# A change to a kernel

A Trainium2 kernel in Tile. Each change is traced through the code before it is run; then its result is given, and at the end why.

## The inputs

From the reference program:

~~~python
D_MODEL = 1024
BATCH = 1
SEQ = 128
DEPTH = 2
DEC_BATCH = 1
DEC_SEQ = 1024
PAST_LEN = 128
GRID_W = 64
N_ATT = (DEPTH + 1) // 2
N_CONV = DEPTH // 2
H_DIFF = 4
DH_DIFF = 64
DIFF_QK = H_DIFF * 2 * DH_DIFF
DIFF_V = H_DIFF * 2 * DH_DIFF
H_MLA = 8
Q_LORA = 256
KV_LORA = 128
QK_NOPE = 64
QK_ROPE = 32
V_MLA = 64
ATT_IN = 2 * DIFF_QK + DIFF_V + Q_LORA + KV_LORA + QK_ROPE
ATT_SPLITS = [DIFF_QK, 2 * DIFF_QK, 2 * DIFF_QK + DIFF_V, 2 * DIFF_QK + DIFF_V + Q_LORA,
              2 * DIFF_QK + DIFF_V + Q_LORA + KV_LORA]
ATT_OUT = DIFF_V + H_MLA * V_MLA
CONV_CH = 512
CONV_WIDTH = 31
POOL_CH = 512
POOL_WINDOWS = (2, 4, 8, 16)
POOL_GROUPS = len(POOL_WINDOWS)
POOL_GC = POOL_CH // POOL_GROUPS
CONV_IN = 2 * CONV_CH + POOL_CH
CONV_OUT = CONV_CH + POOL_CH
D_FF = 4 * D_MODEL
ROPE_BASE = 10000.0
Q_BLOCK = 128
NORM_EPS = 1e-5
DEEPNORM_ALPHA = (2 * DEPTH) ** 0.25
DEEPNORM_BETA = (8 * DEPTH) ** -0.25
kernel_name = 'hybrid_diffattn_mla_conformer_pool_dit'
~~~

The reference program's inputs, by name, type and shape:

~~~text
x_prompt: float32 [1, 128, 1024]
x_sample: float32 [1, 1024, 1024]
cache_diff_k: float32 [1, 1, 128, 4, 128]
cache_diff_v: float32 [1, 1, 128, 4, 128]
cache_mla_ckv: float32 [1, 1, 128, 128]
cache_mla_krope: float32 [1, 1, 128, 32]
c: float32 [1, 1024]
c_ctx: float32 [1024]
w_ada: float32 [2, 1024, 6144]
b_ada: float32 [2, 6144]
ln_mix_g: float32 [2, 1024]
ln_mix_b: float32 [2, 1024]
ln_mlp_g: float32 [2, 1024]
ln_mlp_b: float32 [2, 1024]
w_mlp_in: float32 [2, 1024, 4096]
w_mlp_out: float32 [2, 4096, 1024]
w_att_in: float32 [1, 1024, 1952]
w_uq: float32 [1, 256, 768]
w_ukv: float32 [1, 128, 1024]
q_norm_g: float32 [1, 256]
kv_norm_g: float32 [1, 128]
lam_q1: float32 [1, 64]
lam_k1: float32 [1, 64]
lam_q2: float32 [1, 64]
lam_k2: float32 [1, 64]
diff_norm_g: float32 [1, 128]
w_att_out: float32 [1, 1024, 1024]
w_conv_in: float32 [1, 1024, 1536]
conv_w: float32 [1, 31, 512]
conv_b: float32 [1, 512]
conv_norm_g: float32 [1, 512]
conv_norm_b: float32 [1, 512]
w_pool: float32 [1, 4, 128, 128]
pool_scale: float32 [1, 512]
w_conv_out: float32 [1, 1024, 1024]
~~~

## The kernel

This version passes the check below. Parts that the changes do not touch are left out, as marked.

~~~python
import math
from contextlib import ExitStack, contextmanager
import numpy as np
import concourse.bass as bass
import concourse.tile as tile
from concourse import mybir
from concourse.masks import make_identity
from concourse._compat import with_exitstack
F32 = mybir.dt.float32
F32R = mybir.dt.float32r
AF = mybir.ActivationFunctionType
ALU = mybir.AluOpType
AX = mybir.AxisListType
PSUM = bass.MemoryType.PSUM
P = 128
D = 1024
KD = D // P
# ... lines 18 to 25 left out
HD = 4
HM = 8
NK = 9
CW = 31
PADL = 15
POOLW = (2, 4, 8, 16)
def rope_table():
    def ang(pos, half):
        inv = np.float32(10000.0) ** (-np.arange(half, dtype=np.float32) / np.float32(half))
        return (pos.astype(np.float32)[:, None] * inv.astype(np.float32)[None, :]).astype(np.float32)
    t = np.arange(SEQ_S)
    row, col = t // 64, t % 64
    outs = []
    for half in (16, 8):
        r, c = ang(row, half).astype(np.float64), ang(col, half).astype(np.float64)
        outs.append(np.concatenate([np.cos(r), np.cos(r), np.cos(c), np.cos(c)], 1))
        outs.append(np.concatenate([-np.sin(r), np.sin(r), -np.sin(c), np.sin(c)], 1))
    return np.concatenate(outs, 1).astype(np.float32)
def pool_table():
    out = np.zeros((4, 4, 8), np.float32)
    for g, w in enumerate(POOLW):
        for e, (n, t0) in enumerate(((SEQ_S, 0), (SEQ_S, SEQ_S - 8), (P, 0), (P, P - 8))):
            t = np.arange(t0, t0 + 8)
            lo = np.maximum(t - w // 2, 0)
# ... lines 50 to 56 stand in the diff
    PE, ACT, DVE, POOL, SP = nc.tensor, nc.scalar, nc.vector, nc.gpsimd, nc.sync
    ST = {"a": ACT, "p": POOL, "s": SP}[CFG["st"]]
    LD = {"a": ACT, "p": POOL, "s": SP}[CFG["ld"]]
    dbg = dbg or {}
    def hi(eng, out, src):
        if eng == "a":
            ACT.copy(out, src)
        elif eng == "p":
            POOL.tensor_scalar(out, src, 1.0, 0.0, op0=ALU.mult, op1=ALU.add)
        else:
            DVE.tensor_copy(out, src)
    def lo(eng, out, src, h):
        e = POOL if eng == "p" else DVE
        e.tensor_tensor(out=out, in0=src, in1=h.bitcast(F32), op=ALU.subtract)
    def mm3(ps, l, r, start, stop):
        PE.matmul(ps, l[0], r[0], start=start, stop=False)
        PE.matmul(ps, l[0], r[1], start=False, stop=False)
        PE.matmul(ps, l[1], r[0], start=False, stop=stop)
    def dram(name, shape):
        return tc.dram_tile(shape, F32, name=name)
    class Pipe:
        def __init__(self):
            self.gens = []
        def add(self, g, skip=0):
            if next(g, self) is not self:
                self.gens.append([g, skip])
        def step(self):
            left = []
            for it in self.gens:
                if it[1] > 0:
                    it[1] -= 1
                elif next(it[0], self) is self:
                    continue
# ... lines 90 to 94 left out
    def run_all(g):
        for _ in g:
            pass
    class Order:
# ... lines 99 to 101 left out
        def __init__(self, bufs, rings={}):
            self.free = dict(bufs)
            self.rings = {r: dict(slots=[True] * n, next=0) for r, n in rings.items()}
            self.ops = []
        def slots(self, b):
# ... lines 107 to 109 left out
            return name, r, [(r["next"] + i) % size for i in range(min(n, size))], (r["next"] + n) % size
# ... lines 111 to 120 left out
        def take(self, op):
            for b in op["take"]:
                if b in self.free:
                    self.free[b] -= 1
                else:
                    name, r, op[b if isinstance(b, str) else b[0]], r["next"] = self.slots(b)
# ... lines 127 to 135 left out
        def add(self, eng, ns, fn, deps=(), take=(), give=(), prio=None):
# ... lines 137 to 144 left out
        def emit(self, spare=None):
# ... lines 146 to 150 left out
            while left:
# ... lines 152 to 156 left out
                for e, ops in todo.items():
                    if until[e] > now:
                        later.append(until[e])
                        continue
                    for op in ops[: self.AHEAD]:
                        at = self.ready(op)
                        if at is None:
                            continue
                        if at > now:
                            later.append(at)
                            continue
                        if any(b in short for b in op["take"]) or not self.has(op):
                            short.update(op["take"])
                            continue
# ... lines 171 to 173 left out
                    else:
                        op = spare and spare(e, now)
                        if not op:
                            continue
# ... lines 178 to 184 left out
                assert left == 0 or later and now < 10 ** 6, "no step can go on"
# ... lines 186 to 192 left out
    const = ctx.enter_context(tc.tile_pool(name="const", bufs=1))
    big = ctx.enter_context(tc.tile_pool(name="big", bufs=6))
    rawp = ctx.enter_context(tc.tile_pool(name="rawp", bufs=2))
    def raw_tile(name):
        return rawp.tile([P, 1024], F32, tag="raw", name=name)
    def phase(es, side):
        def mk(nm, b, **k):
            if "space" not in k:
                k["side"] = side
            return es.enter_context(tc.tile_pool(name=nm, bufs=b, reuse_waits="tile", **k))
        return mk
    wcount = [0]
    def load_w(src, pool, mid=None, engs=("a", "v"), name="w"):
        n = wcount[0]
        wcount[0] += 1
        raw = raw_tile(f"raw{n}")
        dst = raw if mid is None else raw.rearrange("p (m n) -> p m n", m=mid)
        SP.dma_start(out=dst, in_=src)
        w = pool.tile([P, 2, 1024], F32R, tag="w", name=f"{name}{n}")
        hi(engs[0], w[:, 0], raw)
        lo(engs[1], w[:, 1], raw, w[:, 0])
        return w
    ident = const.tile([P, P], F32, name="ident")
    make_identity(nc, ident)
# ... lines 217 to 221 left out
    convw = const.tile([P, 4, CW], F32, name="convw")
    cs = const.tile([P, KD, 2], F32, name="cs")
    pick = const.tile([P, 2, 2], F32R, name="pick")
    mods = {}
    for l in range(2):
        for s in (0, 1, 3, 4):
            mods[l, s] = const.tile([P, 2, KD], F32, name=f"mod{l}{s}")
    lam = const.tile([P, 1], F32, name="lam")
    gate_d = {(l, s): dram(f"gate{l}{s}", [2, D]) for l in range(2) for s in (2, 5)}
    xres_d = dram("xres", [NT, P, D])
    COL = {}
    def setup_cond(sp, pst):
        rows = sp.tile([16, P], F32, name="crow")
        for i, name in enumerate(("c", "c_ctx")):
            src = a[name]
            src = src if len(src.shape) == 1 else src.rearrange("x n -> (x n)")
            SP.dma_start(out=rows[8 * i : 8 * i + 8, :], in_=src.rearrange("(r p) -> r p", p=P))
        ps = pst.tile([P, 512], F32, tag="t", name="pscrow")
        PE.transpose(ps[:, :16], rows, ident[:16, :16])
        ACT.activation(cs, ps[:, :16].rearrange("p (c k) -> p k c", c=2), AF.Silu)
        pk = sp.tile([P, 2, 2], F32, name="pk")
        DVE.memset(pk, 0.0)
        for c in range(2):
            DVE.memset(pk[:, c, c : c + 1], 1.0)
# ... lines 246 to 253 stand in the diff
            r = 0
            for name, n in ls:
                src = a[name]
                src = src if len(src.shape) == 1 else src.rearrange("x n -> (x n)")
                SP.dma_start(out=rows[r : r + n, :], in_=src.rearrange("(r p) -> r p", p=P))
                COL[name] = (i, r)
                r += n
                yield
            ps = pst.tile([P, 512], F32, tag="t", name=f"psrow{i}")
            PE.transpose(ps[:, :r], rows[:r, :], ident[:r, :r])
            DVE.tensor_copy(vecs[:, i, :r], ps[:, :r])
        cw = sp.tile([P, 512], F32, name="cw")
        SP.dma_start(out=cw[:CW, :], in_=a["conv_w"][0])
        ps = pst.tile([P, 512], F32, tag="t", name="pscw")
        for i in range(4):
            PE.transpose(ps[:, i * P : i * P + CW], cw[:CW, i * P : (i + 1) * P], ident[:CW, :CW])
        DVE.tensor_copy(convw, ps.rearrange("p (g n) -> p g n", g=4)[:, :, :CW])
        yield
        lq = sp.tile([P, 4, 64], F32, name="lq")
        for j, n in enumerate(("lam_q1", "lam_k1", "lam_q2", "lam_k2")):
            SP.dma_start(out=lq[:, j, :], in_=a[n][0].partition_broadcast(P))
            yield
        lpr = sp.tile([P, 2, 64], F32, name="lpr")
        DVE.tensor_tensor(out=lpr, in0=lq[:, 0::2, :], in1=lq[:, 1::2, :], op=ALU.mult)
        ls = sp.tile([P, 2], F32, name="ls")
        DVE.tensor_reduce(out=ls, in_=lpr, axis=AX.X, op=ALU.add)
        le = sp.tile([P, 2], F32, name="le")
        ACT.activation(le, ls, AF.Exp)
        DVE.tensor_tensor(out=lam, in0=le[:, 0:1], in1=le[:, 1:2], op=ALU.subtract)
        DVE.tensor_scalar(lam, lam, float(LAM_INIT), None, op0=ALU.add)
    def vec(name, k=0, n=1):
        i, r = COL[name]
        return vecs[:, i, r + k : r + k + n]
    gm = {}
    def ada(l, s, h, sp, psm, pst, engs, raws=None, rb=3, ab_=1, between=None):
        c0 = s * D + h * 512
        def raw_half(name):
            return raws.tile([P, 1024], F32, tag="raw", bufs=rb, name=name) if raws else raw_tile(name)
        on_pe = [k for k in range(KD) if engs[2 * k % len(engs)] == "t"]
        off_pe = [k for k in range(KD) if k not in on_pe]
        if on_pe:
            ps = psm[0].tile([P, 512], F32, tag=psm[1], name=f"ada{l}{s}{h}")
        if off_pe:
            acc = sp.tile([P, 2, 512], F32, tag="w", bufs=ab_, name=f"acc{l}{s}{h}")
        for k2 in range(4):
            i = wcount[0]
            wcount[0] += 1
            raw = raw_half(f"raw{i}")
            SP.dma_start(out=raw.rearrange("p (m n) -> p m n", m=2),
                         in_=a["w_ada"][l, k2 * 256 : (k2 + 1) * 256, c0 : c0 + 512].rearrange("(m p) n -> p m n", p=P))
            for _ in range(CFG["bt"]) if between else ():
                next(between, None)
            for m in range(2):
                k = 2 * k2 + m
                rv = raw[:, m * 512 : (m + 1) * 512]
                if k in on_pe:
                    PE.matmul(ps[:2, :], cs[:, k, :], rv, start=k == on_pe[0], stop=k == on_pe[-1] and not off_pe)
                    continue
                for c in range(2):
                    w, e = cs[:, k, c : c + 1], engs[(2 * k + c) % len(engs)]
                    if k == off_pe[0]:
                        (POOL if e == "p" else DVE).tensor_scalar(acc[:, c], rv, w, 0.0, op0=ALU.mult, op1=ALU.add)
                    elif e == "v":
                        DVE.scalar_tensor_tensor(out=acc[:, c], in0=rv, scalar=w, in1=acc[:, c], op0=ALU.mult, op1=ALU.add)
                    else:
                        t = sp.tile([P, 512], F32, tag="am", bufs=ab_, name=f"at{l}{s}{h}{k}{c}")
                        if e == "a":
                            ACT.activation(t, rv, AF.Copy, scale=w)
                        else:
                            POOL.tensor_scalar(t, rv, w, 0.0, op0=ALU.mult, op1=ALU.add)
                        POOL.tensor_tensor(out=acc[:, c], in0=acc[:, c], in1=t, op=ALU.add)
        yield
        if not on_pe:
            ps = psm[0].tile([P, 512], F32, tag=psm[1], name=f"ada{l}{s}{h}")
        for c in range(2) if off_pe else ():
            parts = raw_half(f"ap{l}{s}{h}{c}").rearrange("p (i n) -> p i n", i=2).bitcast(F32R)
            hi("a", parts[:, 0], acc[:, c])
            lo(CFG["qe"][2], parts[:, 1], acc[:, c], parts[:, 0])
            for i in range(2):
                PE.matmul(ps[:2, :], pick[:, c, :], parts[:, i], start=c == 0 and i == 0 and not on_pe, stop=c == 1 and i == 1)
        am = sp.tile([P, 512], F32, tag="am", bufs=ab_, name=f"am{l}{s}{h}")[:2]
        hi(CFG["qe"][3], am, ps[:2, :])
        yield
        pt = pst[0].tile([P, 512], F32, tag=pst[1], name=f"adat{l}{s}{h}")
        for k in range(4):
            PE.transpose(pt[:, k * 2 : k * 2 + 2], am[:, k * P : (k + 1) * P], ident[:2, :2])
        if (l, s) not in mods and (l, s) not in gm:
            gm[l, s] = sp.tile([P, 2, KD], F32, tag="gm", name=f"gm{l}{s}")
        mt = mods.get((l, s), gm.get((l, s)))
        b = vec("b_ada", l * 48 + s * KD + 4 * h, 4).unsqueeze(1).broadcast_to([P, 2, 4])
        DVE.tensor_tensor(out=mt[:, :, 4 * h : 4 * h + 4], in0=pt[:, :8].rearrange("p (k c) -> p c k", k=4), in1=b, op=ALU.add)
        if (l, s) in gate_d and h == 1:
            pg = pst[0].tile([P, 512], F32, tag=pst[1], name=f"gt{l}{s}")
            PE.transpose(pg[:16, :P], mt.rearrange("p c k -> p (c k)"), ident)
# ... lines 348 to 353 stand in the diff
        B = const.tile([P, 2, KD], F32, name=f"B{key}")
        DVE.tensor_scalar(A, mods[l, s_sc], 1.0, None, op0=ALU.add)
        if ln is None:
            B = mods[l, s_sh]
        else:
            g = vec(ln[0], ln[2] * KD, KD).unsqueeze(1).broadcast_to([P, 2, KD])
            b = vec(ln[1], ln[2] * KD, KD).unsqueeze(1).broadcast_to([P, 2, KD])
            DVE.tensor_tensor(out=B, in0=A, in1=b, op=ALU.mult)
            DVE.tensor_tensor(out=B, in0=B, in1=mods[l, s_sh], op=ALU.add)
            DVE.tensor_tensor(out=A, in0=A, in1=g, op=ALU.mult)
        ab[key] = (A, B)
    def make_xm(key, n, src, tmp, pst, engs=("p", "v"), xb=3):
        A, B = ab[key]
        xh = big.tile([P, KD, 384], F32R, tag="big", name=f"xh_{key}{n}")
        xl = big.tile([P, KD, 384], F32R, tag="big", name=f"xl_{key}{n}")
        segs = [(0, 384, 0)] if n < 2 else [(0, 256, 0), (256, 384, 1)]
        for k in range(KD):
            ps = pst.tile([P, 512], F32, tag="t", name=f"xt_{key}{n}{k}")
            for j in range(3):
                PE.transpose(ps[:, j * P : (j + 1) * P], src[3 * n + j][:, k * P : (k + 1) * P], ident)
            t = tmp.tile([P, 384], F32, tag="xt", bufs=xb, name=f"xm_{key}{n}{k}")
            for s0, s1, c in segs:
                ACT.activation(t[:, s0:s1], ps[:, s0:s1], AF.Identity, scale=A[:, c, k : k + 1], bias=B[:, c, k : k + 1])
            hi(engs[0], xh[:, k, :], t)
            lo(engs[1], xl[:, k, :], t, xh[:, k, :])
# ... lines 379 to 383 left out
        st = sp.tile([P, 2, 6], F32, tag="bst", name=f"bst{i}")
# ... lines 385 to 392 left out
    def norm_tile(r, sp, i, on_act=False):
# ... lines 394 to 400 left out
    def load_bc(dst, src_row):
        SP.dma_start(out=dst, in_=src_row.partition_broadcast(P))
# ... lines 403 to 421 left out
    def rope(out, src, tab, nh, d, t, tmp, tag, lo_eng="p"):
# ... lines 423 to 425 left out
        cos = tab[:, t, 0, :].unsqueeze(1).broadcast_to([P, nh, d])
        DVE.tensor_tensor(out=t1, in0=src, in1=cos, op=ALU.mult)
# ... lines 428 to 430 left out
        for f in range(2):
            DVE.tensor_tensor(out=tv[:, :, :, f, :], in0=sv[:, :, :, 1 - f, :],
                              in1=sin[:, :, f, :].unsqueeze(1).broadcast_to([P, nh, 2, h]), op=ALU.mult)
        POOL.tensor_tensor(out=out, in0=t1, in1=t2, op=ALU.add)
    def load_section(wpl, c0, n, raws=None, engs=("a", "v")):
        out = []
        for k2 in range(4):
            i = wcount[0]
            wcount[0] += 1
            raw = raws.tile([P, 1024], F32, tag="raw", bufs=8, name=f"raw{i}") if raws else raw_tile(f"raw{i}")
            rv = raw.rearrange("p (m n) -> p m n", m=2)[:, :, :n]
            SP.dma_start(out=rv, in_=a["w_att_in"][0][k2 * 256 : (k2 + 1) * 256, c0 : c0 + n].rearrange("(m p) n -> p m n", p=P))
            for m in range(2):
                w = wpl.tile([P, 2, 512], F32R, tag="w", name=f"wa{i}{m}")
                hi(engs[0], w[:, 0, :n], rv[:, m])
                lo(engs[1], w[:, 1, :n], rv[:, m], w[:, 0, :n])
                out.append(w)
        return out
    def att_in_phase(x, es, wpl, ws):
        with es:
# ... lines 451 to 455 left out
            late = phase(first, "left")("ai_late", 1)
            psm = pool("ai_psm", 2, space=PSUM)
# ... lines 458 to 464 left out
            SP.dma_start(out=tab64, in_=rt[:, :, 0:128].rearrange("p t (c n) -> p t c n", c=2))
            SP.dma_start(out=tab32, in_=rt[:, :, 128:192].rearrange("p t (c n) -> p t c n", c=2))
            wuq = late.tile([P, 2, 2, 768], F32R, name="wuq")
            for k in range(2):
                raw = tmp.tile([P, 1024], F32, tag="qs", name=f"rawuq{k}")
                SP.dma_start(out=raw[:, :768], in_=a["w_uq"][0, k * P : (k + 1) * P, :])
                hi("a", wuq[:, 0, k, :], raw[:, :768])
                lo("v", wuq[:, 1, k, :], raw[:, :768], wuq[:, 0, k, :])
            wkv = late.tile([P, 2, 2, 512], F32R, name="wkv")
            raw = raw_tile("rawukv")
            SP.dma_start(out=raw, in_=a["w_ukv"][0])
            rv = raw.rearrange("p (h two e) -> p two h e", two=2, e=64)
            for j in range(2):
                hv = wkv[:, 0, j, :].rearrange("p (h e) -> p h e", e=64)
                ACT.copy(hv, rv[:, j])
                DVE.tensor_tensor(out=wkv[:, 1, j, :].rearrange("p (h e) -> p h e", e=64), in0=rv[:, j],
# ... lines 481 to 483 left out
            load_bc(kvg_bc, a["kv_norm_g"][0])
            def tok_cols(t):
                return t * P if t < NS else TOK
            def mla_v(t, slot):
                c0 = {**{i: i * P for i in range(NS)}, "ctx": SEQ_S, "prompt": TOK}[slot]
                ps = psu.tile([P, 512], F32, tag="mm", name=f"mv{slot}")
                mm3(ps, [ckvT[:, i, c0 : c0 + P] for i in range(2)], [wkv[:, i, 1, :] for i in range(2)], True, True)
                if slot == "prompt":
                    vmp = tmp.tile([P, 512], F32, tag="stg", bufs=CFG["stg"], name="vmp")
# ... lines 493 to 505 left out
            SP.dma_start(out=cc, in_=a["cache_mla_ckv"][0, 0])
            ck = tmp.tile([P, 512], F32, tag="stg", bufs=CFG["stg"], name="ck")
            SP.dma_start(out=ck, in_=a["cache_diff_k"][0, 0].rearrange("t h d -> t (h d)"))
            cv = tmp.tile([P, 512], F32, tag="stg", bufs=CFG["stg"], name="cv")
            SP.dma_start(out=cv, in_=a["cache_diff_v"][0, 0].rearrange("t h d -> t (h d)"))
            ps = pst.tile([P, 512], F32, tag="t", name="pscc")
            PE.transpose(ps[:, :P], cc, ident)
            evac2(ps[:, :P], ckvT[:, 0, SEQ_S:TOK], ckvT[:, 1, SEQ_S:TOK])
            ps = pst.tile([P, 512], F32, tag="t", name="psck")
            for h in range(HD):
                PE.transpose(ps[:, h * P : (h + 1) * P], ck[:, h * P : (h + 1) * P], ident)
            kc = tmp.tile([P, 512], F32, tag="stg", bufs=CFG["stg"], name="kc")
# ... lines 518 to 528 left out
            SP.dma_start(out=kp0[:, 64:96], in_=a["cache_mla_krope"][0, 0])
            ps = pst.tile([P, 512], F32, tag="t", name="pskp")
            PE.transpose(ps[:, :P], kp0, ident)
            kp_out(ps[64:, :P], SEQ_S)
            kpp = late.tile([P, P], F32, name="kpp")
            def project(ws, t, n, name):
                ps = (psu if name == "sec_q" and t % 2 else psm).tile([P, 512], F32, tag="mm", name=f"{name}{t}")
                for k in range(KD):
                    mm3(ps[:, :n], xop(x, t, k), [ws[k][:, i, :n] for i in range(2)], k == 0, k == KD - 1)
                return ps
            def sec_a(t, ps):
# ... lines 540 to 551 left out
                if t < NS:
                    kpv = tmp.tile([P, 32], F32, tag="kpv", name=f"kpv{t}")
                    DVE.tensor_copy(kpv, ps[:, 384:416])
                    rope(an[:, 480:512].unsqueeze(1), kpv.unsqueeze(1), tab32, 1, 32, t, tmp, "kp")
# ... lines 556 to 562 left out
                pt = pst.tile([P, 512], F32, tag="t", name=f"sat{t}")
                for j in range(4):
                    PE.transpose(pt[:, j * P : (j + 1) * P], an[:, j * P : (j + 1) * P], ident)
                cq = early.tile([P, 2, 256], F32R, tag="cq", bufs=1, name=f"cq{t}")
                for j in range(2):
                    g = vec("q_norm_g", j)
                    pv = pt[:, j * P : (j + 1) * P]
# ... lines 570 to 574 left out
                g = vec("kv_norm_g")
                ch = ckvT[:, 0, c0 : c0 + P]
                ACT.activation(ch, pt[:, 256:384], AF.Copy, scale=g)
                DVE.scalar_tensor_tensor(out=ckvT[:, 1, c0 : c0 + P], in0=pt[:, 256:384], scalar=g, in1=ch.bitcast(F32),
                                         op0=ALU.mult, op1=ALU.subtract)
                if t < NS:
                    kp_out(pt[64:, 384:512], c0)
                else:
                    DVE.tensor_copy(kpp[64:, :], pt[64:, 384:512])
                yield
                qs = tmp.tile([P, HM, P], F32, tag="qs", name=f"qs{t}")
                for hf in range(2):
                    pq = psu.tile([P, 512], F32, tag="mm", name=f"uq{t}{hf}")
                    for k in range(2):
                        mm3(pq[:, :384], [cq[:, i, k * P : (k + 1) * P] for i in range(2)],
                            [wuq[:, i, k, hf * 384 : (hf + 1) * 384] for i in range(2)], k == 0, k == 1)
                    ACT.activation(qs[:, hf * 4 : hf * 4 + 4, 0:96], pq[:, :384].rearrange("p (h e) -> p h e", h=4), AF.Copy, scale=-(96 ** -0.5))
# ... lines 592 to 597 left out
                for hf in range(2):
                    pq = pst.tile([P, 512], F32, tag="t", name=f"qmt{t}{hf}")
                    for h in range(4):
                        PE.transpose(pq[:, h * P : (h + 1) * P], qs[:, hf * 4 + h, :], ident)
                    if t < NS:
                        st = tmp.tile([P, 4, 2, P], F32R, tag="stgv", name=f"qms{t}{hf}")
                        evac2(pq.rearrange("p (h n) -> p h n", h=4), st[:, :, 0, :], st[:, :, 1, :])
                        for i in range(2):
                            ST.dma_start(out=qm_d[:, hf * 4 : hf * 4 + 4, i, t * P : (t + 1) * P], in_=st[:, :, i, :].bitcast(F32))
                    else:
                        st = tmp.tile([P, 512], F32, tag="stg", bufs=CFG["stg"], name=f"qmp{hf}")
                        ACT.copy(st, pq)
# ... lines 610 to 623 left out
            def tr_out(st, dst, t, nm):
                n = st.shape[1]
                for g in range(n // 4):
                    pt = pst.tile([P, 512], F32, tag="t", name=f"{nm}t{t}{g}")
                    for j in range(4):
                        PE.transpose(pt[:, j * P : (j + 1) * P], st[:, g * 4 + j, :], ident)
                    so = tmp.tile([P, 4, P], F32, tag="stg", bufs=CFG["stg"], name=f"{nm}o{t}{g}")
                    hi("a" if g == 0 or nm == "q" and CFG["qe"][1] == "a" else "v", so, pt.rearrange("p (j n) -> p j n", j=4))
                    ST.dma_start(out=dst[:, g * 4 : g * 4 + 4, t * P : (t + 1) * P], in_=so)
            def split_qk(rop, t, nm):
                st = tmp.tile([P, 8, P], F32, tag="qs", name=f"{nm}s{t}")
                hv = st[:, :, 0:64].bitcast(F32R)
                hi("a", hv, rop)
                POOL.tensor_tensor(out=st[:, :, 64:128], in0=rop, in1=st[:, :, 0:64], op=ALU.subtract)
                return st
            def sec_k(t, ps):
# ... lines 640 to 645 left out
                else:
                    kp = tmp.tile([P, 512], F32, tag="stg", bufs=CFG["stg"], name="kprm")
# ... lines 648 to 651 left out
            def prompt_tr(src, slot):
                pt = pst.tile([P, 512], F32, tag="t", name=f"prt{slot}")
                for j in range(4):
                    PE.transpose(pt[:, j * P : (j + 1) * P], src[:, j * P : (j + 1) * P], ident)
                so = tmp.tile([P, 512], F32, tag="stg", bufs=CFG["stg"], name=f"pro{slot}")
                DVE.tensor_copy(so, pt)
                ST.dma_start(out=pd_d[:, slot, :], in_=so)
            def sec_v(t, ps):
# ... lines 660 to 663 left out
                else:
                    vp = tmp.tile([P, 512], F32, tag="stg", bufs=CFG["stg"], name="vprm")
                    ACT.copy(vp, ps)
                    ST.dma_start(out=o["new_diff_v"][0, 0].rearrange("t h d -> t (h d)"), in_=vp)
                    ST.dma_start(out=pd_d[:, 2, :], in_=vp)
                yield
            def sec_q(t, ps):
                qv = qx.tile([P, 512], F32, tag="qraw", name=f"qraw{t}")
                ACT.activation(qv, ps, AF.Copy, scale=-0.125)
                if t < NS:
                    rq = tmp.tile([P, 8, 64], F32, tag="rop", name=f"rq{t}")
                    rope(rq, qv.rearrange("p (h d) -> p h d", d=64), tab64, 8, 64, t, tmp, "q")
                    st = split_qk(rq, t, "q")
                yield
                if t < NS:
                    pt = pst.tile([P, 512], F32, tag="t", name=f"qrt{t}")
                    for j in range(4):
                        PE.transpose(pt[:, j * P : (j + 1) * P], qv[:, j * P : (j + 1) * P], ident)
                    so = qx.tile([P, 4, P], F32, tag="qro", name=f"qro{t}")
                    hi(CFG["qe"][0], so, pt.rearrange("p (j n) -> p j n", j=4))
# ... lines 684 to 687 left out
            def mla_k(pair):
                cols = slice(pair * P, (pair + 1) * P)
                lw = [wkv[:, i, 0, cols] for i in range(2)]
                for n in range(3):
                    ps = psu.tile([P, 512], F32, tag="mm", name=f"mk{pair}{n}")
# ... lines 693 to 697 left out
                ps = psu.tile([P, 512], F32, tag="mm", name=f"mkp{pair}")
# ... lines 699 to 705 left out
            ws = run(ws, 512, sec_k, (1024, 512), lambda i: mla_k(CFG["mk"].index(i)) if i in CFG["mk"] else None)
            first.close()
            qx = pool("ai_qx", CFG["qx"])
            mid = pool("ai_mid", 1)
            raws = pool("ai_raw", CFG["wa"])
            halves = [(s_, h_) for s_ in (2, 3, 4) for h_ in range(2)]
            def ada_at(i):
                if i in CFG["hp"]:
                    pipe.add(ada(0, *halves.pop(0), mid, (psa, "t"), (psa, "t"), CFG["ae"][1], raws, CFG["wa"], CFG["ab"]), CFG["al"])
# ... lines 715 to 717 left out
            make_ab("f0", 0, 3, 4, ("ln_mix_g", "ln_mix_b", 0))
    def attention_phase():
        ot = [[big.tile([P, KD, 384], F32R, tag="big", name=f"o{part}{n}") for part in range(2)] for n in range(3)]
        with ExitStack() as es:
# ... lines 722 to 725 left out
            vp = pool("at_v", 2)
# ... lines 727 to 731 left out
            def o_parts(k, rows, tok0, n, eh, el, f32src):
                done = 0
                while done < n:
                    c, off = divmod(tok0 + done, 384)
# ... lines 736 to 745 left out
            DVE.tensor_scalar(dg, vec("diff_norm_g"), 1.0 - LAM_INIT, None, op0=ALU.mult)
# ... lines 747 to 789 left out
            class Prompt:
# ... lines 791 to 793 left out
                        self.st = sp.tile([P, 3, 8], F32, tag="pst", bufs=2, name=f"pst{self.nm}")
# ... lines 795 to 814 left out
                def attend_plan(self, od, pr, w, g, rows, give):
                    def tr():
                        self.pt = pst.tile([P, 512], F32, tag="t", name=f"pt{self.nm}{g}")
# ... lines 818 to 832 left out
            class PromptDiff(Prompt):
# ... lines 834 to 844 left out
                def plan(self, od, pr, after):
# ... lines 846 to 852 left out
                    def parts(f):
# ... lines 854 to 885 left out
                return [[ptp.tile([P, 3, 256], F32R, tag="pt", name=f"p{part}{g}{nm}") for g in range(3)] for part in range(2)]
            class Unit:
# ... lines 888 to 916 left out
                def tr(self, g):
                    if self.j == 0:
                        for part in range(2):
                            self.pair.pt[part][g] = ptp.tile([P, 3, 256], F32R, tag="pt", name=f"p{part}{g}{self.nm}")
# ... lines 921 to 1138 left out
    def out_phase(l, ot, w_name, x_first, key, before=None):
        with ExitStack() as es:
# ... lines 1141 to 1150 left out
                pss = [pp.tile([P, 512], F32, tag="mm", name=f"op{l}{t}{h}") for h in range(2)]
# ... lines 1152 to 1156 left out
            if l == 0:
# ... lines 1158 to 1160 left out
                psm = pool("op_psm", 5, space=PSUM)
# ... lines 1162 to 1165 left out
            else:
                wpl = pool("op_w", 4)
                psm = pool("op_psm", 4, space=PSUM)
# ... lines 1169 to 1198 left out
                norm_tile(r, sp, f"o{l}{t}", on_act=CFG["op_act"])
# ... lines 1200 to 1212 left out
    def mlp_phase(l, x, key):
        last = l == 1
        NCH = FF // 256
        with ExitStack() as es:
# ... lines 1217 to 1220 left out
            hp = pool("ml_h", 1)
# ... lines 1222 to 1228 left out
            for i in range(4):
                hp.tile([P, 2, 2, 384], F32R, tag=f"h{3 - i if l else i}", name=f"h{l}_{i}")
# ... lines 1231 to 1242 left out
            def m1(c, n, w):
                ht = hp.tile([P, 2, 2, 384], F32R, tag=f"h{(3 * c + n) % 4}", name=f"h{l}{c}{n}")
                for m in range(2):
                    ps = ps1.tile([P, 512], F32, tag="mm", name=f"m1{l}{c}{n}{m}")
                    for k in range(KD):
                        wt = w[k // 4]
# ... lines 1249 to 1262 left out
                    ps = ps2.tile([P, 512], F32, tag="mm", name=f"m2{l}{c}{t}{h}")
# ... lines 1264 to 1293 left out
            def finish(t, lt):
# ... lines 1295 to 1304 left out
                if last:
                    (POOL if t < CFG["fin_pool"] else DVE).tensor_tensor(out=y[t], in0=y[t], in1=lt[:, 0, :], op=ALU.mult)
# ... lines 1307 to 1311 left out
            for c in range(NCH - 1):
                if adas:
                    pipe.add(ada(*adas.pop(0), adp, (pst, "t"), (pst, "t"), CFG["ae"][2]))
                elif c == RQ and not last:
                    make_ab("a1", 1, 0, 1, ("ln_mlp_g", "ln_mlp_b", 0))
                    make_ab("f1", 1, 3, 4, ("ln_mix_g", "ln_mix_b", 1))
# ... lines 1318 to 1321 left out
                if 0 <= q < 4:
                    assert not adas and not pipe.gens
                    if gs is None:
                        gs = adp.tile([P, D], F32, tag="w", name=f"gs_{l}")
                        load_bc(gs, gate_d[l, 5][0])
                    qs = slice(q * 256, (q + 1) * 256)
                    lh = adp.tile([P, 2, 256], F32, tag="am", name=f"lngb_q{l}{q}")
                    load_bc(lh[:, 0, :], a["ln_mix_g"][l][qs])
                    load_bc(lh[:, 1, :], a["ln_mix_b"][l][qs])
                    POOL.tensor_scalar(lh, lh, ALPHA, 0.0, op0=ALU.mult, op1=ALU.add)
                if end:
                    w2n = load2(c + 1)
                    if last:
                        tl = big.tile([P, 3, D], F32, tag="big", name="tail")
                        lt, gp = tl[:, :2], tl[:, 2]
                        load_bc(lt[:, 0, :], a["ln_mlp_g"][l])
                        load_bc(lt[:, 1, :], a["ln_mlp_b"][l])
# ... lines 1339 to 1342 left out
                for n in range(3):
# ... lines 1344 to 1355 left out
                    for t in CFG["eo"] if end and n == 2 else range(3 * n, 3 * n + 3):
# ... lines 1357 to 1361 left out
                    if end:
                        if n < 2:
                            hts[c + 1, n + 1] = m1(c + 1, n + 1, w1[c + 1])
                        if gp is None:
                            gp = hp.tile([P, 1536], F32, tag=f"h{3 * (c + 1) % 4}", name="gp")[:, :D]
                            load_bc(gp, gate_d[l, 5][1])
                        if not last:
                            x_next.append(make_xm(key, n, y, tmp, pst, engs=CFG["xm_engs"] if n < 2 else CFG["xm_last"]))
# ... lines 1370 to 1372 left out
    def conv_phase(x):
# ... lines 1374 to 1377 left out
        sp = pool("cv_s", 2)
        vp = pool("cv_a", 4)
        zp = pool("cv_z", 4)
        pool = phase(inner, "right")
        if CFG["cvo"]:
            cp = pool("cv_c", 2)
        up = pool("cv_u", 3)
        if not CFG["cvo"]:
            cp = pool("cv_c", 2)
        psm = pool("cv_psm", 4, space=PSUM)
# ... lines 1388 to 1398 left out
        Order.CHAIN = CFG["chain"]
        od = Order({}, {"raw": 2, "w": 4, "mm": 4, "sg": 3, "tap": 3, "cn": 3, "u": 3, "k": 2, "wdg": 2, "l": 2})
        def pieces(n, pad):
            return [(0, 384, pad + n * 384)] if n < 2 else [(0, 256, pad + 768), (256, 128, 2 * pad + SEQ_S)]
        def load(src, mid, lo_eng, pri, name):
            box = {}
            def dma():
                box["raw"] = raw = raw_tile(f"raw{name}")
                SP.dma_start(out=raw.rearrange("p (m n) -> p m n", m=mid), in_=src)
                box["w"] = wp.tile([P, 2, 1024], F32R, tag="w", name=name)
            w = d = box["op"] = od.add("sp", 2500, dma, take=("raw", "w"), prio=pri)
            w = od.add("a", 1050, lambda: hi("a", box["w"][:, 0], box["raw"]), [w], prio=pri)
            w = od.add(lo_eng, 1130 if lo_eng == "v" else 2300, lambda: lo(lo_eng, box["w"][:, 1], box["raw"], box["w"][:, 0]), [w], give=(("raw", d),), prio=pri)
            return box, w
        def proj(box, n, nm, ready, pri, give=()):
            def fn():
                box[nm, n] = ps = psm.tile([P, 512], F32, tag="mm", name=f"cv{nm}{n}")
                w = box["w"]
                for k in range(KD):
                    mm3(ps[:, :384], [w[:, i, k * P : (k + 1) * P] for i in range(2)], [x[n][i][:, k, :] for i in range(2)], k == 0, k == KD - 1)
            return od.add("pe", 3850, fn, ready + late[n], take=("mm",), give=give, prio=pri)
        late = [[], [], [od.add("x", CFG["late"], lambda: None)]]
        us, cv, acps, dgs, zs, gated, wrs, win, done, tabs = {}, {}, {}, {}, {}, {}, {}, {}, {}, {}
        last = [None] * 3
        def conv_in(i, pri):
            (bg, rg), (ba, ra) = [load(W[:, c * P : (c + 1) * P].rearrange("(k p) n -> p k n", p=P), KD, CFG["clo"][2 * i + e], pri, f"wc{c}")
# ... lines 1425 to 1431 left out
            for n in range(3):
# ... lines 1433 to 1441 left out
                s = od.add("a", 500, sig, [g], take=("sg",), give=(("mm", g),), prio=pri)
                gated[i, n] = od.add("v", 480, mul, [s, q, st], give=(("mm", q), ("sg", s)), prio=pri)
        never = dict(end=None, eng=None)
        class Taps:
            def __init__(self, i, c0, c1):
                self.i, self.c0, self.c1, self.m = i, c0, c1, c1 - c0
                self.need = gated[i, min((c1 + PADL - 1) // 384, 2)]
                self.at, self.v, self.ends = CFG["npe"][i], None, []
# ... lines 1450 to 1456 left out
            def acc(self, c0, c1):
                if self.i not in cv:
                    cv[self.i] = vp.tile([P, UN], F32, tag="acc", name=f"acc{self.i}")
                return cv[self.i][:, c0:c1]
            def step(self, now, last):
# ... lines 1462 to 1470 left out
                def fn():
                    src, w = self.tap(j, self.c0, self.c1)
                    acc = self.acc(self.c0, self.c1)
                    if begins:
                        DVE.tensor_scalar(acc, src, w, 0.0 if CFG["npe"][self.i] else vec("conv_b", self.i), op0=ALU.mult, op1=ALU.add)
                    else:
                        DVE.scalar_tensor_tensor(out=acc, in0=src, scalar=w, in1=acc, op0=ALU.mult, op1=ALU.add)
# ... lines 1478 to 1489 left out
        def pe_taps(i):
            npe = CFG["npe"][i]
            for n, (c0, c1) in enumerate(PCH[i] if npe else ()):
                box = {}
                def fn(c0=c0, c1=c1, box=box, n=n):
                    box["ps"] = psk.tile([P, 512], F32, tag="k", name=f"tp{i}{n}")[:, : c1 - c0]
                    for j in range(npe):
                        PE.matmul(box["ps"], dgs[i][:, j, :], us[i][:, j + c0 : j + c1], start=j == 0, stop=j == npe - 1)
                p = od.add("pe", npe * (c1 - c0) * 168 // 100, fn, [gated[i, min((c1 + PADL - 1) // 384, 2)], diags[i]], take=("k",), give=(("wdg", diags[i]),) if n == 2 else (), prio=CFG["ppri"][i])
                over = [u for u in units if u.i == i and u.c0 < c1 and c0 < u.c1]
                def merge(c0=c0, c1=c1, box=box):
                    acc = cv[i][:, c0:c1]
                    DVE.scalar_tensor_tensor(out=acc, in0=box["ps"], scalar=vec("conv_b", i), in1=acc, op0=ALU.add, op1=ALU.add)
# ... lines 1503 to 1506 left out
        def diag(i):
            npe = CFG["npe"][i]
            def fn():
                dgs[i] = sp.tile([P, max(CFG["npe"]), P], F32, tag="wdg", bufs=2, name=f"wdg{i}")
                for j in range(npe):
                    ACT.activation(dgs[i][:, j, :], ident, AF.Copy, scale=convw[:, i, j : j + 1])
            if npe:
                diags[i] = od.add("a", 280 * npe, fn, [us[i, "op"]], take=("wdg",), prio=500 + i)
        def spare(e, now):
            if e == "v":
                live = [u for u in units if u.at < CW][: CFG["live"]]
                for force in (False, True):
                    for u in live:
# ... lines 1520 to 1522 left out
        def pool_in(gs, pri):
            zin = {g: [] for g in gs}
            ws = {g: load(W[:, (8 + g) * P : (9 + g) * P].rearrange("(k p) n -> p k n", p=P), KD, CFG["clo"][8 + g], pri, f"wz{g}") for g in gs}
# ... lines 1526 to 1532 left out
            for n in range(3):
                for g in gs:
# ... lines 1535 to 1539 left out
                    zin[g].append(od.add("a", 500, out, [q, st[g]], give=(("mm", q),), prio=pri))
            for g in gs:
                windows(g, zin[g], pri + CFG["wpri"])
        def windows(g, ready, pri):
            w, box = POOLW[g], {}
            e = CFG["we"][g]
# ... lines 1546 to 1565 left out
        def parts(n):
            if n not in oc:
                oc[n] = [big.tile([P, KD, 384], F32R, tag="big", name=f"oc{part}{n}") for part in range(2)]
            return oc[n]
        def pool_out(g, n, pri):
            box = {}
            sc = vec("pool_scale", g)
            def fn():
                m = 384 if n < 2 else ZN - 768
                box["ps"] = psl.tile([P, 512], F32, tag="t", name=f"wp{g}{n}")
                PE.matmul(box["ps"][:, :m], wrs[g], zs[g][:, HB + n * 384 : HB + n * 384 + m], start=True, stop=True)
            def out(part):
                for c0, d0, q in [(0, 0, 384)] if n < 2 else [(0, 0, 256), (256 + HB, 256, 128)]:
                    oh, ol = [t[:, 4 + g, d0 : d0 + q] for t in parts(n)]
# ... lines 1580 to 1587 left out
        def norm(n, pri):
            xn, ready = {}, []
            need = [op for i in range(4) for op in done[i, n]] + [done.get(n - 1)]
            for j in range(3):
                t = 3 * n + j
                b = {}
                def tr(t=t, b=b):
                    c0 = t * P if t < NS else SEQ_S + PADL
                    b["ps"] = ps = psk.tile([P, 512], F32, tag="k", name=f"ct{t}")
                    for i in range(4):
                        PE.transpose(ps[:, i * P : (i + 1) * P], cv[i][:, c0 : c0 + P], ident)
# ... lines 1599 to 1617 left out
            for i in range(4):
                b = {}
                def back(i=i, b=b):
                    b["ps"] = ps = psl.tile([P, 512], F32, tag="t", name=f"cb{n}{i}")
                    for j in range(3):
                        PE.transpose(ps[:, j * P : (j + 1) * P], xn[j][:, i * P : (i + 1) * P], ident)
                def silu(i=i, b=b):
                    b["t"] = sp.tile([P, 384], F32, tag="sg", bufs=3, name=f"cs{n}{i}")
                    ACT.activation(b["t"], b["ps"][:, :384], AF.Silu, scale=vec("conv_norm_g", i), bias=vec("conv_norm_b", i))
                p = done[n] = od.add("pe", 340, back, ready, take=("l",), give=[("cn", r) for r in ready] if i == 3 else (), prio=pri)
                s = od.add("a", 560, silu, [p], take=("sg",), give=(("l", p),), prio=pri)
                oh = CFG["ohi"]
                w = od.add(oh, 560, lambda i=i, b=b: hi(oh, parts(n)[0][:, i, :], b["t"]), [s, last[n]], prio=pri)
                od.add("v", 470, lambda i=i, b=b: lo("v", parts(n)[1][:, i, :], b["t"], parts(n)[0][:, i, :]), [w], give=(("sg", s),), prio=pri)
        def small():
            tabs["pcnt"] = sp.tile([P, 4, 4, HB], F32, tag="pcnt", bufs=1, name="pcnt")
            load_bc(tabs["pcnt"], a["pcnt"])
            for g in range(4):
                wrs[g] = sp.tile([P, P], F32, tag="wpr", bufs=4, name=f"wpr{g}")
                SP.dma_start(out=wrs[g], in_=a["w_pool"][0, g])
        tabs["op"] = od.add("sp", 2000, small, prio=250)
        for n, w in enumerate(CFG["cord"]):
# ... lines 1640 to 1644 left out
        units += [Taps(i, PCH[i][a_][0], PCH[i][b_][1]) for i, a_, b_ in CFG["tseq"]]
        for i in range(4):
            pe_taps(i)
        for n in range(3):
            norm(n, CFG["npri"])
            for g in (int(c) for w in CFG["cord"] if isinstance(w, str) for c in w):
                pool_out(g, n, CFG["npri"])
        wo = {}
        for k in (4, 5, 6, 7):
            box, _ = load(a["w_conv_out"][0, k * P : (k + 1) * P, :], 1, CFG["wolo"], CFG["wopri"], f"wo1{k}")
            wo[k] = box
        with tc.manual_schedule(engines={getattr(mybir.EngineType, e) for e in CFG["cman"]}):
            od.emit(spare)
        inner.close()
        return [oc[n] for n in range(3)], ({k: b["w"] for k, b in wo.items()}, psl, outer, mid.close)
    es_in = ExitStack()
    wpl = phase(es_in, "left")("ai_w", CFG["wp"])
    with ExitStack() as es:
        pool = phase(es, "right")
        xp = pool("s0x", CFG["xb"])
        tmp = pool("s0t", 2)
        psm = pool("s0_psm", 2, space=PSUM)
        pst = pool("s0_pst", 3, space=PSUM)
        with tc.manual_schedule(engines={mybir.EngineType.SP}):
            with ExitStack() as es2:
                pool = phase(es2, "right")
                sp = pool("s0", 1)
                ap_ = pool("s0a", 1)
# ... lines 1673 to 1682 stand in the diff
                    for t in range(3 * n, 3 * n + 3):
                        xs[t] = xp.tile([P, D], F32, tag="x", name=f"x0_{t}")
                        SP.dma_start(out=xs[t], in_=x_in(t))
# ... lines 1686 to 1691 stand in the diff
            x[1] = make_xm("a0", 1, xs, tmp, pst, xb=2)
    att_in_phase(x, es_in, wpl, ws)
    ot = attention_phase()
    wp = ctx.enter_context(tc.tile_pool(name="wp", bufs=4, side="right", reuse_waits="tile"))
    with tc.manual_schedule(engines={mybir.EngineType.SP}):
        x = out_phase(0, ot, "w_att_out", True, "f0")
    x = mlp_phase(0, x, "a1")
    oc, before = conv_phase(x)
    with ExitStack() as es:
        if CFG["spo"]:
            es.enter_context(tc.manual_schedule(engines={mybir.EngineType.SP}))
        x = out_phase(1, oc, "w_conv_out", False, "f1", before)
    mlp_phase(1, x, None)
_INS = ['x_prompt', 'x_sample', 'cache_diff_k', 'cache_diff_v', 'cache_mla_ckv', 'cache_mla_krope', 'c', 'c_ctx',
        'w_ada', 'b_ada', 'ln_mix_g', 'ln_mix_b', 'ln_mlp_g', 'ln_mlp_b', 'w_mlp_in', 'w_mlp_out',
        'w_att_in', 'w_uq', 'w_ukv', 'q_norm_g', 'kv_norm_g', 'lam_q1', 'lam_k1', 'lam_q2', 'lam_k2', 'diff_norm_g', 'w_att_out',
        'w_conv_in', 'conv_w', 'conv_b', 'conv_norm_g', 'conv_norm_b', 'w_pool', 'pool_scale', 'w_conv_out']
_OUTS = [('y_prompt', (1, 128, 1024)), ('y_sample', (1, 1024, 1024)), ('new_diff_k', (1, 1, 128, 4, 128)),
         ('new_diff_v', (1, 1, 128, 4, 128)), ('new_mla_ckv', (1, 1, 128, 128)), ('new_mla_krope', (1, 1, 128, 32))]
def kernel(**inputs):
    import numpy as _np
    import concourse.bacc as _bacc
    import concourse.tile as _tile
    from concourse import mybir as _mybir
# ... lines 1716 to 1731 left out
~~~

## The check

Each version is built for the chip and then run in the instruction-level simulator with its race detector on. The run must end, and the outputs must be finite and agree with the reference within bounds. A version can fail by a data race, a semaphore race, a deadlock, NaN or inf, wrong values, a read of memory that it has not written, or a refusal by the build. The simulator fills memory that was never written with NaN and refuses most reads of bytes that still belong to an earlier tile. Tile gives a tile its slot at its first write; tiles of one tag take their slots in the order in which the code first writes them, while other ready work may be reordered; a deadlock over slots is found when the kernel is built.

## Change 1, to the kernel above

~~~diff
--- before.py
+++ after.py
@@ -50,7 +50,7 @@
             hi = np.minimum(t + w // 2 - 1, n - 1)
             out[g, e] = w / (hi - lo + 1).astype(np.float32)
     return out
-CFG = {'fin_v': (6, 7), 'eo': (8, 6, 7), 'xm_last': ('p', 'v'), 'cvo': 0, 'spo': 0, 'wt': 0, 'wopri': 2000, 'wolo': 'v', 'mk': (2, 3, 4, 5), 'al': 1, 'ab': 2, 'hp': (0, 2, 5, 7, 10, 12), 'oa': (2, 5), 'bt': 2, 'xb': 6, 'qe': 'aapa', 'wp': 10, 'sa': ('p', 'v'), 'ae': ('vvvvtttttttttttt', 'v', 'vp', 'va'), 'pn': (46, 62), 'dpri': {'AV': 279, 'TF': -71, 'T': 79, 'CB': 324, 'O': -91, 'RC': 21, 'EX': 285, 'MX': 29, 'LO': 71, 'HI': 12, 'S': -214, 'N': -247, 'NO': 34}, 'dlp': (0, 1, 2), 'mpri': {'AV': 298, 'TF': -153, 'T': -2, 'CB': 63, 'O': 155, 'RC': -35, 'EX': 194, 'MX': 108, 'LO': 298, 'HI': -84, 'S': -403, 'N': 48, 'NO': -214}, 'mlp': (), 'qx': 2, 'a0': 1, 'stg': 3, 'wa': 4, 'st': 'a', 'ld': 's', 'sp_prio': 0, 'm1_prio': (0, 0, 0), 'rq': (10, 10), 'wo': 'vvvvvvvv', 'op_act': True, 'op_xm': ('a', 'v'), 'fin_pool': 9, 'xm_engs': ('p', 'v'), 'lo': 'ppp', 'nd': (21, 21, 20, 16), 'npe': (8, 8, 8, 8), 'cord': (0, 1, 2, 3, '3', '2', '10'), 'tpri': 1000, 'npri': 0, 'wpri': 0, 'cpri': 0, 'we': 'pppp', 'oxb': 2, 'tseq': ((0, 0, 0), (0, 1, 2), (1, 0, 2), (2, 0, 2), (3, 0, 0), (3, 1, 1), (3, 2, 2)), 'live': 4, 'pq': 2, 'sth': 6, 'chain': 60, 'ohi': 'a', 'ppri': (110, 210, 310, 410), 'late': 25000, 'clo': 'vvvvvvvvvvvv', 'cman': ('Activation', 'DVE', 'Pool'), 'tch': (((0, 369), (369, 1167)), ((0, 1167),), ((0, 1167),), ((0, 384), (384, 768), (768, 1167)))}
+CFG = {'fin_v': (6, 7), 'eo': (8, 6, 7), 'xm_last': ('p', 'v'), 'cvo': 0, 'spo': 0, 'wt': 0, 'wopri': 2000, 'wolo': 'v', 'mk': (2, 3, 4, 5), 'al': 1, 'ab': 2, 'hp': (0, 2, 5, 7, 10, 12), 'oa': (2, 5), 'ao': (0, 1, 2), 'bt': 2, 'xb': 6, 'qe': 'aapa', 'wp': 10, 'sa': ('p', 'v'), 'ae': ('vvvvtttttttttttt', 'v', 'vp', 'va'), 'pn': (46, 62), 'dpri': {'AV': 279, 'TF': -71, 'T': 79, 'CB': 324, 'O': -91, 'RC': 21, 'EX': 285, 'MX': 29, 'LO': 71, 'HI': 12, 'S': -214, 'N': -247, 'NO': 34}, 'dlp': (0, 1, 2), 'mpri': {'AV': 298, 'TF': -153, 'T': -2, 'CB': 63, 'O': 155, 'RC': -35, 'EX': 194, 'MX': 108, 'LO': 298, 'HI': -84, 'S': -403, 'N': 48, 'NO': -214}, 'mlp': (), 'qx': 2, 'a0': 1, 'stg': 3, 'wa': 4, 'st': 'a', 'ld': 's', 'sp_prio': 0, 'm1_prio': (0, 0, 0), 'rq': (10, 10), 'wo': 'vvvvvvvv', 'op_act': True, 'op_xm': ('a', 'v'), 'fin_pool': 9, 'xm_engs': ('p', 'v'), 'lo': 'ppp', 'nd': (21, 21, 20, 16), 'npe': (8, 8, 8, 8), 'cord': (0, 1, 2, 3, '3', '2', '10'), 'tpri': 1000, 'npri': 0, 'wpri': 0, 'cpri': 0, 'we': 'pppp', 'oxb': 2, 'tseq': ((0, 0, 0), (0, 1, 2), (1, 0, 2), (2, 0, 2), (3, 0, 0), (3, 1, 1), (3, 2, 2)), 'live': 4, 'pq': 2, 'sth': 6, 'chain': 60, 'ohi': 'a', 'ppri': (110, 210, 310, 410), 'late': 25000, 'clo': 'vvvvvvvvvvvv', 'cman': ('Activation', 'DVE', 'Pool'), 'tch': (((0, 369), (369, 1167)), ((0, 1167),), ((0, 1167),), ((0, 384), (384, 768), (768, 1167)))}
 @with_exitstack
 def trunk(ctx: ExitStack, tc: tile.TileContext, a: dict, o: dict, dbg=None):
     nc = tc.nc
@@ -246,8 +246,8 @@
         DVE.tensor_copy(pick, pk)
     def setup(sp, pst):
         lists = [
-            [("b_ada", 96), ("conv_b", 4), ("conv_norm_g", 4), ("conv_norm_b", 4), ("pool_scale", 4)],
-            [("ln_mix_g", 16), ("ln_mix_b", 16), ("ln_mlp_g", 16), ("ln_mlp_b", 16), ("q_norm_g", 2), ("kv_norm_g", 1), ("diff_norm_g", 1)],
+            [("b_ada", 96)],
+            [("conv_b", 4), ("conv_norm_g", 4), ("conv_norm_b", 4), ("pool_scale", 4), ("ln_mix_g", 16), ("ln_mix_b", 16), ("ln_mlp_g", 16), ("ln_mlp_b", 16), ("q_norm_g", 2), ("kv_norm_g", 1), ("diff_norm_g", 1)],
         ]
         for i, ls in enumerate(lists):
             rows = sp.tile([P, P], F32, name=f"rows{i}")
@@ -348,6 +348,42 @@
             gs = sp.tile([16, P], F32, tag="gs", name=f"gs{l}{s}")
             DVE.tensor_copy(gs, pg[:16, :P])
             ST.dma_start(out=gate_d[l, s].rearrange("c (k p) -> (c k) p", p=P), in_=gs)
+    def ada_rows(l, s, sp, psm, pst, off, raws, between):
+        ps = [psm[0].tile([P, 512], F32, tag=psm[1], name=f"ada{l}{s}{h}") for h in range(2)]
+        acc = [sp.tile([P, 2, 512], F32, tag="w", bufs=2, name=f"acc{l}{s}{h}") for h in range(2)]
+        on = [k for k in range(KD) if k not in off]
+        for k in range(KD):
+            i = wcount[0]
+            wcount[0] += 1
+            raw = raws.tile([P, 1024], F32, tag="raw", bufs=8, name=f"raw{i}")
+            SP.dma_start(out=raw, in_=a["w_ada"][l, k * P : (k + 1) * P, s * D : (s + 1) * D])
+            if k % 4 == 3:
+                next(between, None)
+            for h in range(2):
+                rv = raw[:, h * 512 : (h + 1) * 512]
+                if k in on:
+                    PE.matmul(ps[h][:2, :], cs[:, k, :], rv, start=k == on[0], stop=False)
+                    continue
+                for c in range(2):
+                    w = cs[:, k, c : c + 1]
+                    if k == off[0]:
+                        DVE.tensor_scalar(acc[h][:, c], rv, w, 0.0, op0=ALU.mult, op1=ALU.add)
+                    else:
+                        DVE.scalar_tensor_tensor(out=acc[h][:, c], in0=rv, scalar=w, in1=acc[h][:, c], op0=ALU.mult, op1=ALU.add)
+        for h in range(2):
+            for c in range(2):
+                parts = raws.tile([P, 2, 512], F32, tag="raw", bufs=8, name=f"ap{l}{s}{h}{c}").bitcast(F32R)
+                hi("a", parts[:, 0], acc[h][:, c])
+                lo("v", parts[:, 1], acc[h][:, c], parts[:, 0])
+                for i in range(2):
+                    PE.matmul(ps[h][:2, :], pick[:, c, :], parts[:, i], start=False, stop=c == 1 and i == 1)
+            am = sp.tile([P, 512], F32, tag="am", bufs=2, name=f"am{l}{s}{h}")[:2]
+            hi("a", am, ps[h][:2, :])
+            pt = pst[0].tile([P, 512], F32, tag=pst[1], name=f"adat{l}{s}{h}")
+            for k in range(4):
+                PE.transpose(pt[:, k * 2 : k * 2 + 2], am[:, k * P : (k + 1) * P], ident[:2, :2])
+            b = vec("b_ada", l * 48 + s * KD + 4 * h, 4).unsqueeze(1).broadcast_to([P, 2, 4])
+            DVE.tensor_tensor(out=mods[l, s][:, :, 4 * h : 4 * h + 4], in0=pt[:, :8].rearrange("p (k c) -> p c k", k=4), in1=b, op=ALU.add)
     ab = {}
     def make_ab(key, l, s_sh, s_sc, ln):
         A = const.tile([P, 2, KD], F32, name=f"A{key}")
@@ -1673,10 +1709,10 @@
                 raws = pool("s0w", 8)
                 setup_cond(sp, pst)
                 small = setup(sp, pst)
+                next(small)
+                next(small)
                 for s_ in range(2):
-                    for h_ in range(2):
-                        run_all(ada(0, s_, h_, ap_, (psm, "mm"), (pst, "t"), CFG["ae"][0], raws, 8, between=small))
-                run_all(small)
+                    ada_rows(0, s_, ap_, (psm, "mm"), (pst, "t"), CFG["ao"], raws, small if s_ else iter(()))
                 make_ab("a0", 0, 0, 1, None)
                 xs, x = {}, [None] * 3
                 def load_x(n):
@@ -1686,6 +1722,7 @@
                 load_x(2)
                 x[2] = make_xm("a0", 2, xs, tmp, pst, xb=2)
                 ws = load_section(wpl, 1536, 416, raws, CFG["sa"])
+                run_all(small)
                 load_x(0)
             x[0] = make_xm("a0", 0, xs, tmp, pst, xb=2)
             load_x(1)
~~~

### Trace

1. Hunks in order.
 - `CFG` gains `'ao': (0, 1, 2)`. `'ae'` stays.
 - `setup` lists: list 0 holds only `b_ada`, and the conv and pool vectors move to the front of list 1. Touches `rows0`, `rows1`, `vecs`, `COL`.
 - New `ada_rows`: two "mm" PSUM tiles, two `acc` tiles (tag "w", bufs 2), raw tiles and `parts` from tag "raw" (8), `am` (bufs 2), `pt` from "t", writes `mods[l, s]`.
 - Call site: `next(small)` twice, then `ada_rows` for s_=0 and 1.
 - `run_all(small)` moves behind `load_section`, still inside `es2`.

2. Generator position. The first `next(small)` issues the `b_ada` DMA into `rows0[0:96]`, sets `COL["b_ada"] = (0, 0)` and yields. The second resumes, leaves the inner loop with r=96, transposes `rows[:96, :]` and copies to `vecs[:, 0, :96]`. It then makes `rows1`, loads `conv_b` and yields. So the code that writes `vecs[:, 0]` precedes every `vec("b_ada", ...)` in `ada_rows`. The highest index there is 0*48 + 8 + 4 + 4 = 16, below 96. With s_=0, `between` is `iter(())`. With s_=1, k=3 and k=7 each advance once: `conv_norm_g`, `conv_norm_b`. `run_all` takes the rest.

3. Does list 1 fit? 4+4+4+4 = 16, plus 4*16 = 64, plus 2+1+1 gives 84 rows. `rows` is [P, P], so 84 fits, and `ident[:84, :84]` fits. The shape of `vecs` is in left-out lines. The old list 0 wrote 96+16 = 112 columns through the same `vecs[:, i, :r]`, so the per-list width is at least 112. Readers go through `vec` and `COL`, which carry the new (i, r).

4. Does anything read a vector of list 1 before `run_all(small)`? `make_ab("a0", 0, 0, 1, None)` takes the `ln is None` branch and reads `mods` only. `make_xm` reads `ab`, `ident`, `src`. `load_section` reads weights. `lam` and `convw` belong to later phases. None reads early.

5. Arithmetic of `ada_rows`, s=0. off=(0,1,2), on=[3..7]. k=0: `tensor_scalar` writes all of `acc[h][:, c]` for h, c in {0,1}. k=1, 2: `scalar_tensor_tensor` adds in place. k=3: matmul with start=True into `ps[0]` and `ps[1]`, each a separate bank tile. k=4..7 start=False. Then `pick` matmuls for c=0,1, i=0,1, start=False, the last stop=True. A start therefore clears only its own bank (the Trainium skill's PSUM page: `first_mm` clears the bank containing the output), and no two groups share one. Every k is counted once, for both c.
 `pick[:, c, :]` sends the partition sum of acc c to row c. `pick` is copied from `pk` in `setup_cond` beforehand. Fp32 and fp32r matmuls already mixed in one group in `ada` with `'vvvvtttt...'` (k=0,1 off), and the operands keep the same types.

6. Source slices: `w_ada[l, k*P:(k+1)*P, s*D:(s+1)*D]` is [128, 1024]; half h is columns s*D + h*512, the same as `c0` in `ada`. `cs[:, k, :]` is chunk k. Output: `mods[l, s][:, :, 4h:4h+4]` for h=0,1 covers all 8 of KD, before `make_ab`. The transposes write `pt[:, 0:8]`, exactly what is read. `am` is [:2], fully written by ACT over 512 columns.

7. Operand rules. `lo("v", ...)` is a DVE subtract with SBUF inputs `acc` and `parts[:, 0]`, both starting at partition 0. ACT reads PSUM into `am`. GpSimd is not given PSUM. `parts` calls `.bitcast(F32R)` directly on the tile; tiles elsewhere take `.rearrange`, `.shape` and slicing directly, while printed bitcasts come after a slice or a rearrange. This leaves a small residual doubt about the builder.

8. Slots of tag "raw", 8 of 4096 B. First-write order: raw0..7, four `ap00*`, raw8..15, four `ap01*`, four section raws. `ap0000` needs one slot: raw0 is freed once DVE has read both halves. The four aps can take the slots of raw0..3; raw3 is freed by PE. raw8 can take raw4's slot, and so on, and raw12 can take that of `ap0000`, freed after its lo and matmul. Could SP, kept in written order, block something an ap needs? The aps need acc (raw0..2), all issued on SP before raw8. The `ps` matmuls need raw3..7, also earlier. For s=1 the same holds, with `rows1` DMAs at k=3 and 7 waiting on no raw. Section raws follow the `ap01*`, which need raw8..15 only. No cycle.

9. `acc`: two slots, both live for s=0. `acc010` waits for the hi and lo of `acc000`, which depend on ACT and an ap slot already reachable. PSUM "mm": 2 tiles live; `ada010` waits for the `am` copy of `ada000`, whose matmuls need nothing of s=1. "t" has 3, each used briefly. `psrow1` now comes after the `xt` tiles of x[2]; its DMAs sit on SP behind `load_section` and x tiles 6..8, none of which need `psrow1`. `wpl` has 10 slots for 8 section tiles. `xp` has 6 for tiles 6,7,8,0,1,2; `load_x(1)` waits for readers of 6..8. If `rows0` and `rows1` share one slot, `conv_b`'s DMA waits for the `rows0` transpose, which needs only the earlier `b_ada` DMA.

10. Space in this phase. big 6*12288 = 73728; rawp 8192; `wpl` 40960; x 24576; xt 3072; s0 about 5200; raws 32768; `s0a` was 6144 and is now 2*4096 + 2*2048 = 12288. The sum is about 200800. Printed const tiles, with about 1000 for `vecs`, add about 3200, giving about 204000 against about 208 KiB. Some const tiles are left out, yet about 9 KB stays free, outside the 5 KiB band.

11. Races. Every new access is to a pool tile in a Tile program, so the dependencies are generated. DVE writes `acc` in place with identical input and output patterns. SP's DMA into `rows1` writes disjoint rows, all before the transpose that reads `rows[:84]`. Closing `es2` comes after `run_all(small)`, so `cw`, `lq`, `rows1` have their readers recorded within the pool's life.

12. Weighing. No fault was found. The riskiest new access is the "raw" ring shared by raws and `ap` tiles with SP in fixed order; it is closed by the aps depending only on raws issued earlier. Next is `vec("b_ada")`, closed by the second `next(small)`, which emits the copy to `vecs[:, 0, :96]`. What remains is the direct bitcast and unseen const bytes. The forecast is a pass.

Verdict before the run: it passes the check (chance of passing: 88 in 100).

### Result

The version passed the check. It also gave the right result on a Trainium2 chip.

## Why change 1 passed

A near version read memory that it had not written, or went out of bounds:

~~~text
RuntimeError: Attempt to read data for sbuf tensor vecs_73 (id: 9) accessed memory that's uninitialized
~~~

From that version to this one:

~~~diff
--- before.py
+++ after.py
@@ -1711,4 +1711,5 @@
                 small = setup(sp, pst)
                 next(small)
+                next(small)
                 for s_ in range(2):
                     ada_rows(0, s_, ap_, (psm, "mm"), (pst, "t"), CFG["ao"], raws, small if s_ else iter(()))
@@ -1720,7 +1721,7 @@
                         SP.dma_start(out=xs[t], in_=x_in(t))
                 load_x(2)
-                run_all(small)
                 x[2] = make_xm("a0", 2, xs, tmp, pst, xb=2)
                 ws = load_section(wpl, 1536, 416, raws, CFG["sa"])
+                run_all(small)
                 load_x(0)
             x[0] = make_xm("a0", 0, xs, tmp, pst, xb=2)
~~~

The weak point is generator timing. `setup` yields right after each vector's DMA, so the first `next(small)` only loads `b_ada` into `rows0`. The transpose and `DVE.tensor_copy(vecs[:, i, :r], ps[:, :r])` are emitted only on the next resume. The first `ada_rows` gets `iter(())`, so its `next(between, None)` advances nothing, yet it ends by reading `vec("b_ada", l * 48 + s * KD + 4 * h, 4)`. The second `next(small)` emits the copy of `vecs[:, 0, :96]` first. The highest column read by the two calls is 15.

The near version lacks exactly that second `next(small)`. Its message names `vecs_73` as uninitialized. It names no instruction; the reader is likely the `tensor_tensor` bias add of s=0. There the copy would first be emitted at k=3 of s=1, after that read in code order. Tile orders a read only behind writes already traced.

The other difference, the place of `run_all(small)`, does not bear on it. Both places follow both `ada_rows` calls and precede any printed reader of list 1.

The deciding rule, that a generator emits only up to its `yield`, comes from the code; the refusal of unwritten bytes comes from the message.

The trace in hindsight. The forecast was right. Step 2 decided it: the second resume transposes and copies `vecs[:, 0, :96]` before any `b_ada` read, while s=0 gets an empty iterator. Step 9 is false in "its DMAs sit on SP behind `load_section`": of the eleven `rows1` loads, `conv_b`, `conv_norm_g` and `conv_norm_b` are issued earlier, and eight come after. Its conclusion stands, since none of them needs `psrow1`. Step 2 gives 16 as the highest index of `b_ada` read; 16 is the exclusive end of the last slice, and the highest column read is 15, which leaves its conclusion unchanged. The first-write order of step 8, the 84 rows of step 3 and the sum near 200800 bytes of step 10 recount correctly. The result settles the direct `.bitcast(F32R)` on a tile and the space left for unseen const tiles. Step 3's width of `vecs` and step 10's const bytes rested on left-out lines.

To carry over. When setup code is a generator and a change alters how often or where it is advanced, list what each `next` emits up to its `yield`, and check that the copy into a shared tile is emitted before the first reader, above all where a caller passes an empty iterator.
